# A change to a kernel

A Trainium2 kernel in Tile. Each change is traced through the code before it is run; then its result is given, and at the end why.

## The reference

~~~python
import math
import jax, jax.numpy as jnp
from jax import lax
import numpy as np
D_MODEL = 1024
BATCH = 1
SEQ = 1024
DEPTH = 1
HEAD_DIM = 64
MIX_WIDTH = D_MODEL
ATTN_WIDTH = MIX_WIDTH // 2
FOURIER_WIDTH = MIX_WIDTH - ATTN_WIDTH
N_FOURIER_GROUPS = FOURIER_WIDTH // HEAD_DIM
N_Q_HEADS = ATTN_WIDTH // HEAD_DIM
Q_PER_KV = 4
N_KV_HEADS = N_Q_HEADS // Q_PER_KV
KV_WIDTH = N_KV_HEADS * HEAD_DIM
IN_PROJ_WIDTH = FOURIER_WIDTH + ATTN_WIDTH + 2 * KV_WIDTH
WINDOW = 128
BLOCK = 128
N_BUCKETS = 32
MAX_DISTANCE = 128
N_EXPERTS = 16
CAPACITY_FACTOR = 2
D_EXPERT = 1024
N_ADA = 6
EPS = 1e-6
kernel_name = "hybrid_fourier_window_gqa_ec_moe_block"
def rmsnorm(x, g):
    xf = x.astype(jnp.float32)
    y = xf * lax.rsqrt(jnp.mean(xf * xf, axis=-1, keepdims=True) + EPS)
    return (y * g.astype(jnp.float32)).astype(x.dtype)
def t5_bucket(rel):
    half = N_BUCKETS // 2
    max_exact = half // 2
    ret = jnp.where(rel > 0, half, 0)
    n = jnp.abs(rel)
    nf = jnp.maximum(n, 1).astype(jnp.float32)
    large = max_exact + (jnp.log(nf / max_exact) / math.log(MAX_DISTANCE / max_exact)
                         * (half - max_exact)).astype(jnp.int32)
    large = jnp.minimum(large, half - 1)
    return ret + jnp.where(n < max_exact, n, large)
def fourier_mix(u, w_f, b_f):
    B, S, _ = u.shape
    ug = u.reshape(B, S, N_FOURIER_GROUPS, HEAD_DIM).astype(jnp.float32)
    mixed = jnp.fft.fft2(ug, axes=(1, 3), norm="ortho").real.astype(u.dtype)
    y = jnp.einsum('bsgc,gcd->bsgd', mixed, w_f) + b_f
    return y.reshape(B, S, FOURIER_WIDTH)
def windowed_gqa(q, k, v, rel_bias, sink):
    B, S = q.shape[:2]
    nb = S // BLOCK
    span = BLOCK + 2 * WINDOW
    pad = ((0, 0), (WINDOW, WINDOW), (0, 0), (0, 0))
    kp = jnp.pad(k, pad)
    vp = jnp.pad(v, pad)
    rel = jnp.arange(span)[None, :] - WINDOW - jnp.arange(BLOCK)[:, None]
    bias = rel_bias[t5_bucket(rel)].astype(jnp.float32)
    bias = bias.transpose(2, 0, 1).reshape(N_KV_HEADS, Q_PER_KV, BLOCK, span)
    band = jnp.abs(rel) <= WINDOW
    sink_l = sink.astype(jnp.float32).reshape(N_KV_HEADS, Q_PER_KV, 1, 1)
    scale = HEAD_DIM ** -0.5
    def one_block(i):
        start = i * BLOCK
        qb = lax.dynamic_slice_in_dim(q, start, BLOCK, axis=1)
        kb = lax.dynamic_slice_in_dim(kp, start, span, axis=1)
        vb = lax.dynamic_slice_in_dim(vp, start, span, axis=1)
        kpos = start - WINDOW + jnp.arange(span)
        valid = band & ((kpos >= 0) & (kpos < S))[None, :]
        logits = jnp.einsum('bqkrd,bjkd->bkrqj', qb, kb).astype(jnp.float32) * scale + bias
        logits = jnp.where(valid, logits, -jnp.inf)
        m = jnp.maximum(jnp.max(logits, axis=-1, keepdims=True), sink_l)
        p = jnp.exp(logits - m)
        denom = jnp.sum(p, axis=-1, keepdims=True) + jnp.exp(sink_l - m)
        return jnp.einsum('bkrqj,bjkd->bqkrd', (p / denom).astype(vb.dtype), vb)
    outs = lax.map(one_block, jnp.arange(nb))
    return outs.transpose(1, 0, 2, 3, 4, 5).reshape(B, S, ATTN_WIDTH)
def expert_choice_moe(h, w_router, w_gate, w_up, w_down):
    B, S, D = h.shape
    cap = CAPACITY_FACTOR * S // N_EXPERTS
    aff = jax.nn.softmax(jnp.einsum('bsd,de->bse', h, w_router).astype(jnp.float32), axis=-1)
    g, idx = lax.top_k(aff.transpose(0, 2, 1), cap)
    xin = jax.vmap(lambda hb, ib: hb[ib])(h, idx)
    a = jnp.einsum('becd,edf->becf', xin, w_gate)
    u = jnp.einsum('becd,edf->becf', xin, w_up)
    y = jnp.einsum('becf,efd->becd', jax.nn.silu(a) * u, w_down)
    y = y * g[..., None].astype(y.dtype)
    return jax.vmap(lambda yb, ib: jnp.zeros((S, D), yb.dtype)
                    .at[ib.reshape(-1)].add(yb.reshape(-1, D)))(y, idx)
def setup_inputs(seed: int = 0) -> dict:
    key = jax.random.key(seed)
    ks = jax.random.split(key, 18)
    f32 = jnp.float32
    nrm = lambda k, shape, s: jax.random.normal(k, shape, f32) * s
    L, D = DEPTH, D_MODEL
    return {
        "x": nrm(ks[0], (BATCH, SEQ, D), 1.0),
        "c": nrm(ks[1], (BATCH, D), 1.0),
        "rel_bias": nrm(ks[2], (N_BUCKETS, N_Q_HEADS), 0.5),
        "w_ada": nrm(ks[3], (L, D, N_ADA * D), 0.5 * D ** -0.5),
        "b_ada": nrm(ks[4], (L, N_ADA * D), 0.02),
        "norm_mix_g": 1.0 + nrm(ks[5], (L, D), 0.02),
        "norm_ffn_g": 1.0 + nrm(ks[6], (L, D), 0.02),
        "w_in": nrm(ks[7], (L, D, IN_PROJ_WIDTH), D ** -0.5),
        "w_fourier": nrm(ks[8], (L, N_FOURIER_GROUPS, HEAD_DIM, HEAD_DIM), HEAD_DIM ** -0.5),
        "b_fourier": nrm(ks[9], (L, N_FOURIER_GROUPS, HEAD_DIM), 0.02),
        "q_norm_g": 1.0 + nrm(ks[10], (L, HEAD_DIM), 0.02),
        "k_norm_g": 1.0 + nrm(ks[11], (L, HEAD_DIM), 0.02),
        "sink": nrm(ks[12], (L, N_Q_HEADS), 1.0),
        "w_out": nrm(ks[13], (L, MIX_WIDTH, D), MIX_WIDTH ** -0.5),
        "w_router": nrm(ks[14], (L, D, N_EXPERTS), D ** -0.5),
        "w_gate": nrm(ks[15], (L, N_EXPERTS, D, D_EXPERT), D ** -0.5),
        "w_up": nrm(ks[16], (L, N_EXPERTS, D, D_EXPERT), D ** -0.5),
        "w_down": nrm(ks[17], (L, N_EXPERTS, D_EXPERT, D), D_EXPERT ** -0.5),
    }
def reference(x, c, rel_bias, w_ada, b_ada, norm_mix_g, norm_ffn_g, w_in, w_fourier,
              b_fourier, q_norm_g, k_norm_g, sink, w_out, w_router, w_gate, w_up, w_down):
    B, S, _ = x.shape
    split_cols = [FOURIER_WIDTH, FOURIER_WIDTH + ATTN_WIDTH, FOURIER_WIDTH + ATTN_WIDTH + KV_WIDTH]
    c_act = jax.nn.silu(c)
    for l in range(DEPTH):
        mod = jnp.einsum('bd,de->be', c_act, w_ada[l]) + b_ada[l]
        sh1, sc1, g1, sh2, sc2, g2 = [m[:, None, :] for m in jnp.split(mod, N_ADA, axis=-1)]
        h = rmsnorm(x, norm_mix_g[l]) * (1.0 + sc1) + sh1
        proj = jnp.einsum('bsd,de->bse', h, w_in[l])
        u_f, q, k, v = jnp.split(proj, split_cols, axis=-1)
        q = rmsnorm(q.reshape(B, S, N_KV_HEADS, Q_PER_KV, HEAD_DIM), q_norm_g[l])
        k = rmsnorm(k.reshape(B, S, N_KV_HEADS, HEAD_DIM), k_norm_g[l])
        v = v.reshape(B, S, N_KV_HEADS, HEAD_DIM)
        y_f = fourier_mix(u_f, w_fourier[l], b_fourier[l])
        y_a = windowed_gqa(q, k, v, rel_bias, sink[l])
        mixed = jnp.einsum('bse,ed->bsd', jnp.concatenate([y_f, y_a], axis=-1), w_out[l])
        x = x + g1 * mixed
        h2 = rmsnorm(x, norm_ffn_g[l]) * (1.0 + sc2) + sh2
        x = x + g2 * expert_choice_moe(h2, w_router[l], w_gate[l], w_up[l], w_down[l])
    return x
_drawn_inputs = setup_inputs
def setup_inputs(seed=0):
    import zlib
    import numpy as np
    out = dict(_drawn_inputs(seed))
    spreads = {}
    factors = {'rel_bias': 4.848,
     'b_ada': 3.583,
     'norm_mix_g': 8.0,
     'norm_ffn_g': 8.0,
     'b_fourier': 8.0,
     'q_norm_g': 8.0,
     'k_norm_g': 8.0,
     'sink': 8.0}
    for name, (base, spread) in spreads.items():
        noise = np.random.default_rng([zlib.crc32(name.encode()), seed]).standard_normal(out[name].shape)
        drawn = base * np.exp(spread * noise) if base else spread * noise
        out[name] = __import__('jax').numpy.asarray(drawn.astype(out[name].dtype))
    for name, factor in factors.items():
        out[name] = (out[name] * factor).astype(out[name].dtype)
    return out
~~~

## The kernel

This version passes the check below. Parts that the changes do not touch are left out, as marked.

~~~python
import math
from contextlib import ExitStack
import numpy as np
import concourse.bass as bass
import concourse.tile as tile
from concourse import mybir
from concourse._compat import with_exitstack
F32 = mybir.dt.float32
F32R = mybir.dt.float32r
BF = mybir.dt.bfloat16
I32 = mybir.dt.int32
AF = mybir.ActivationFunctionType
OP = mybir.AluOpType
AX = mybir.AxisListType
D = 1024
S = 1024
NT = 8
KC = 8
HD = 64
NH = 8
NE = 16
CAP = 128
EPS = 1e-6
NEG = -1.0e30
RAW1, RAW2, RAW3 = 3, 3, 4
VR, SB, PB, WB = 4, 10, 2, 4
NSW, RATE0, RATE1, RATE2 = 4, 1.0, 1.2, 1.6
@with_exitstack
def block_kernel(ctx: ExitStack, tc: tile.TileContext, t_in, out, dbg=None):
    nc = tc.nc
    PE, ACT, DVE, POOL, SP = nc.tensor, nc.scalar, nc.vector, nc.gpsimd, nc.sync
    def dump(name, ap):
        if dbg and name in dbg:
            SP.dma_start(dbg[name], ap)
    x = t_in["x"][0]
# ... lines 36 to 39 left out
    def pool(name, bufs=1, space=None, **kw):
        if space is None:
            return tc.tile_pool(name=name, bufs=bufs, reuse_waits="tile", **kw)
        return tc.tile_pool(name=name, bufs=bufs, space=space, **kw)
# ... lines 44 to 47 left out
    def pt(name="pt"):
        return ps.tile([128, 512], F32, name=name, tag="pt", bufs=2)
    def banks(stack, name, **tags):
        p = stack.enter_context(pool(name, space=bass.MemoryType.PSUM))
        return [lambda t=t, n=n: p.tile([128, 512], F32, name=t, tag=t, bufs=n) for t, n in tags.items()]
    def mm3(o, lh, ll, rh, rl, start, stop):
        PE.matmul(o, lh, rh, start=start, stop=False)
        PE.matmul(o, ll, rh, start=False, stop=False)
        PE.matmul(o, lh, rl, start=False, stop=stop)
    def split(hi, lo, src, eng=None):
        ACT.activation(hi, src, AF.Copy)
        (eng or DVE).tensor_tensor(lo, src, hi.bitcast(F32), op=OP.subtract)
    def raw(shape):
        return raw1.tile(shape, F32, name="raw", tag="raw")
    ident = cst.tile([128, 128], F32, name="ident")
    c_t = cst.tile([128, 8], F32, name="c_t")
    c_act = cst.tile([128, 8], F32, name="c_act")
    cols = cst.tile([128, 4, 8], F32, name="cols")
    bshc, bscc, ng1c, bfc = (cols[:, i, :] for i in range(4))
    ones = cst.tile([128, 128], F32, name="ones")
    mhalf = cst.tile([128, 16], F32, name="mhalf")
    G1c = cst.tile([128, 8], F32, name="G1c")
    sh1c = cst.tile([128, 8], F32, name="sh1c")
    aff = cst.tile([128, NT, NE], F32, name="aff")
    SP.dma_start(c_t, t_in["c"].rearrange("b (p j) -> (b p) j", j=8))
    ACT.activation(c_act, c_t, AF.Silu)
    POOL.memset(ones, 1.0)
    POOL.memset(mhalf, -0.5)
    md = dram.tile([4, D], F32, name="md")
    ydf = dram.tile([NT, 128, 4, 128], F32, name="ydf")
    yda = [dram.tile([128, 4, 128], F32, name=f"yda{t}") for t in range(NT)]
    h2d = dram.tile([S, D], F32, name="h2d")
    def mac(acc, u, n, j0):
        for j in range(n):
            w = c_act[:, j0 + j:j0 + j + 1]
            if j0 + j == 0:
                DVE.tensor_scalar(acc, u[:, j, :], w, None, op0=OP.mult)
            else:
                DVE.scalar_tensor_tensor(acc, u[:, j, :], w, acc, op0=OP.mult, op1=OP.add)
    def drain(g):
        for _ in g:
            pass
    def ada_row(acc, br, part, cc):
        col = part * 1024 + cc * 512
        for jh in range(2):
            u = raw([128, 4, 512])
            SP.dma_start(u, w_ada_v[:, jh * 4:jh * 4 + 4, col:col + 512])
            mac(acc, u, 4, jh * 4)
            yield
        yield
        SP.dma_start(br, b_ada[:, col:col + 512])
        p = pt()
        PE.matmul(p[0:1], ones[:, 0:1], acc, start=True, stop=True)
        DVE.tensor_tensor(br, p[0:1], br, op=OP.add)
        SP.dma_start(md[part - 2:part - 1, cc * 512:cc * 512 + 512], br)
    w_ada_v = w_ada.rearrange("(p j) c -> p j c", j=8)
    w_in_v = w_in.rearrange("(k p) c -> p k c", p=128)
    def rms(pool_, src, name, tag, bufs):
        junk = pool_.tile([128, D], BF, name="junk", tag=tag, bufs=bufs)
        ss = pool_.tile([128, 1], F32, name=name + "s", bufs=3)
        ACT.activation(junk, src, AF.Square, accum_out=ss)
        DVE.tensor_scalar(ss, ss, 1.0 / D, EPS, op0=OP.mult, op1=OP.add)
        rs = pool_.tile([128, 1], F32, name=name + "r", bufs=3)
        POOL.tensor_tensor(rs, ss, mhalf[:, 0:1], op=OP.pow)
        return rs
    p_at, p_u, p_a, p_f, p_b, p_c = (ExitStack() for _ in range(6))
    at = p_at.enter_context(pool("at", side="right"))
    ust = p_u.enter_context(pool("ust", side="right"))
    pa, = banks(p_a, "psA", pa=6)
    p1 = p_a.enter_context(pool("p1"))
    khi = at.tile([128, 2, S], F32R, name="khi")
    klo = at.tile([128, 2, S], F32R, name="klo")
    vf = at.tile([128, NT, 128], F32, name="vf")
    qn = [at.tile([128, 512], F32, name=f"qn{t}") for t in range(NT)]
    gg = at.tile([128, 64], F32, name="gg")
    u_n = [ust.tile([128, 512], F32, name=f"un{t}") for t in range(4)]
    u_hi = ust.tile([128, 4, 512], F32, name="u_hi")
    u_n += [u_hi[:, t, :] for t in range(4)]
    w_h, w_l = [], []
    xs = {}
    def stage():
        return p1.tile([128, 1280], F32, name="ws", bufs=2)
    def load_x(t):
        xs[t] = p1.tile([128, D], F32, name="xt", bufs=4)
        SP.dma_start(xs[t], x[t * 128:(t + 1) * 128, :])
    def norm_x(t):
        rs = rms(p1, xs[t], "x", tag="hf", bufs=2)
        ACT.activation(xs[t], xs[t], AF.Copy, scale=rs)
    def load_mod(kc):
        u = raw([128, 8, 2, 128])
        for i, part in enumerate((1, 0)):
            SP.dma_start(u[:, :, i, :], w_ada_v[:, :, part * 1024 + kc * 128:part * 1024 + kc * 128 + 128])
        return u.rearrange("p j a c -> p j (a c)")
    def mod_mac(kc):
        acc = p1.tile([128, 256], F32, name="macc", bufs=2)
        mac(acc, mods.pop(kc), 8, 0)
        return acc
    def mod_cols(kc, acc, work):
        mp = pt()
        for i in range(2):
            PE.matmul(mp[:, 2 * i:2 * i + 2], acc[:, i * 128:i * 128 + 128], ones[:, 0:2], start=True, stop=True)
        work()
        DVE.scalar_tensor_tensor(G1c[:, kc:kc + 1], mp[:, 0:1], bscc[:, kc:kc + 1], ng1c[:, kc:kc + 1],
                                 op0=OP.add, op1=OP.mult)
        DVE.tensor_tensor(sh1c[:, kc:kc + 1], mp[:, 2:3], bshc[:, kc:kc + 1], op=OP.add)
    def chunk(i, kc0, nk):
        tp = pt()
        n = 2 * nk * 128
        for a in range(nk):
            for s_ in range(2):
                PE.transpose(tp[:, (2 * a + s_) * 128:(2 * a + s_ + 1) * 128],
                             xs[2 * i + s_][:, (kc0 + a) * 128:(kc0 + a + 1) * 128], ident)
        hf = p1.tile([128, 512], F32, name="hf", bufs=2)
        hi = p1.tile([128, 4, 128], F32R, name="hh", bufs=3)
        lo = p1.tile([128, 4, 128], F32R, name="hl", bufs=3)
        for a in range(nk):
            kc = kc0 + a
            ACT.activation(hf[:, a * 256:a * 256 + 256], tp[:, a * 256:a * 256 + 256], AF.Identity,
                           scale=G1c[:, kc:kc + 1], bias=sh1c[:, kc:kc + 1])
        split(hi[:, :2 * nk, :].rearrange("p a b -> p (a b)"), lo[:, :2 * nk, :].rearrange("p a b -> p (a b)"),
              hf[:, :n], POOL)
        return hi, lo
    def qknorm(t, kk):
        q_n = qn[t]
        ACT.activation(sq[:, 512:], kk, AF.Square)
        ACT.activation(sq[:, :512], q_n, AF.Square)
        qs = ust.tile([128, 10], F32, name="qs", bufs=2)
        DVE.tensor_reduce(qs, sq.rearrange("p (h d) -> p h d", d=64), axis=AX.X, op=OP.add)
        DVE.tensor_scalar(qs, qs, 1.0 / HD, EPS, op0=OP.mult, op1=OP.add)
        qr = ust.tile([128, 10], F32, name="qr", bufs=2)
        POOL.tensor_tensor(qr, qs, mhalf[:, :10], op=OP.pow)
        yield
        qv = q_n.rearrange("p (h d) -> p h d", d=64)
        DVE.tensor_tensor(qv, qv, qr[:, :8, None].to_broadcast([128, 8, 64]), op=OP.mult)
        kv_ = kk.rearrange("p (h d) -> p h d", d=64)
        DVE.tensor_tensor(kv_, kv_, qr[:, 8:10, None].to_broadcast([128, 2, 64]), op=OP.mult)
        kd = ust.tile([128, 2, 2, 64], F32, name="kd", bufs=2)
        for dup in range(2):
            DVE.tensor_tensor(kd[:, :, dup, :], kv_, gg[:, None, :].to_broadcast([128, 2, 64]), op=OP.mult)
        yield
        p = pt()
        for kv in range(2):
            PE.transpose(p[:, kv * 128:kv * 128 + 128], kd[:, kv].rearrange("p a d -> p (a d)"), ident)
        split(khi[:, :, t * 128:t * 128 + 128], klo[:, :, t * 128:t * 128 + 128],
              p[:, :256].rearrange("p (a b) -> p a b", b=128))
    mods = {0: load_mod(0)}
    stage()
    for n_ in ("hf", "hh", "hl"):
        p1.tile([128, 4, 128], F32 if n_ == "hf" else F32R, name=n_, bufs=2 if n_ == "hf" else 3)
    load_x(0)
    load_x(1)
    rows = p1.tile([32, 128], F32, name="rows")
    SP.dma_start(ident, t_in["k_ident"])
    SP.dma_start(rows[0:16], b_ada[:, 0:2048].rearrange("l (j p) -> (l j) p", p=128))
    SP.dma_start(rows[16:24], t_in["norm_mix_g"].rearrange("l (j p) -> (l j) p", p=128))
    SP.dma_start(rows[24:28], t_in["b_fourier"].rearrange("l (j a) d -> (l j) (a d)", a=2))
    p = pt()
    PE.transpose(p[:, :28], rows[:28], ident[:28, :28])
    DVE.tensor_copy(cols.rearrange("p a b -> p (a b)")[:, :28], p[:, :28])
    DVE.tensor_scalar(bscc, bscc, 1.0, None, op0=OP.add)
    norm_x(0)
    norm_x(1)
    def prep(i, kc, nk):
        if i:
            return chunk(i, kc, nk)
        r = stage()
        SP.dma_start(r, w_in_v[:, kc, :])
        if kc + 2 < 8:
            mods[kc + 2] = load_mod(kc + 2)
        def work():
            ACT.activation(w_h[kc], r, AF.Copy)
            for eng, c0, c1 in ((POOL, 0, 768), (DVE, 768, 1280)):
                eng.tensor_tensor(w_l[kc][:, c0:c1], r[:, c0:c1], w_h[kc][:, c0:c1].bitcast(F32), op=OP.subtract)
        mod_cols(kc, maccs.pop(kc), work)
        c = chunk(i, kc, nk)
        if kc + 1 < 8:
            maccs[kc + 1] = mod_mac(kc + 1)
        return c
    bg, ada = [], []
    def bg_tick(m):
        for g in bg:
            next(g, None)
        if ada:
            next(ada[0], None)
    def ada_all():
        for part in (2, 4, 3, 5):
            for cc in range(2):
                yield from ada_row(racc, br[0:1], part, cc)
    seq = [(0, kc, 1) for kc in range(8)] + [(i, kc, 2) for i in range(1, 4) for kc in (0, 2, 4, 6)]
    mods[1] = load_mod(1)
    maccs = {0: mod_mac(0)}
    w_h = [p1.tile([128, 1280], F32R, name=f"wh{k}") for k in range(8)]
    w_l = [p1.tile([128, 1280], F32R, name=f"wl{k}") for k in range(8)]
    hs_ = prep(*seq[0])
    accs = None
    for m, (i, kc0, nk) in enumerate(seq):
        if m + 1 < len(seq):
            i2, k2, _ = seq[m + 1]
            nxt = prep(*seq[m + 1])
            if i2 < 3 and k2 == (0 if i2 else 6):
                load_x(2 * i2 + 2)
                load_x(2 * i2 + 3)
            if i2 < 3 and k2 == (6 if i2 else 7):
                norm_x(2 * i2 + 2)
                norm_x(2 * i2 + 3)
        if kc0 == 0:
            accs = [[pa(), pa(), pa()] for _ in range(2)]
        if m == 7:
            ws = [stage(), stage()]
            sq, racc = ws[0][:, :640], ws[0][:, 640:1152]
            br = ws[1][:, :512]
        if m == 8:
            rb = p1.tile([32, 8], F32, name="rb")
            SP.dma_start(rb, t_in["rel_bias"])
            oh, brow = racc[0:32], br[0:8]
            SP.dma_start(oh, t_in["k_bucket"])
            SP.dma_start(brow, t_in["k_band"].to_broadcast([8, 512]))
            p = pt()
            PE.matmul(p[:8], rb, oh, start=True, stop=True)
            DVE.tensor_tensor(brow, p[:8], brow, op=OP.add)
            bd = dram.tile([8, 512], F32, name="bd")
            SP.dma_start(bd, brow)
            bd2 = dram.tile([128, 8, 512], F32, name="bd2")
            SP.dma_start(bd2, bd[None, :, :].to_broadcast([128, 8, 512]))
            ada.append(ada_all())
            qg, kg = (p1.tile([128, 64], F32, name=n_) for n_ in ("qg", "kg"))
            SP.dma_start(qg, t_in["q_norm_g"].to_broadcast([128, 64]))
            SP.dma_start(kg, t_in["k_norm_g"].to_broadcast([128, 64]))
            DVE.scalar_tensor_tensor(gg, qg, HD ** -0.5, kg, op0=OP.mult, op1=OP.mult)
        for a in range(nk):
            kc = kc0 + a
            for s_ in range(2):
                lh, ll = hs_[0][:, 2 * a + s_, :], hs_[1][:, 2 * a + s_, :]
                for acc, c0, c1 in zip(accs[s_], (0, 512, 1024), (512, 1024, 1280)):
                    mm3(acc[:, :c1 - c0], lh, ll, w_h[kc][:, c0:c1], w_l[kc][:, c0:c1], kc == 0, kc == 7)
                if kc < 7:
                    bg_tick(2 * kc + s_)
                else:
                    t = 2 * i + s_
                    au, aq, ak = accs[s_]
                    kk = ust.tile([128, 128], F32, name="kk", bufs=2)
                    ACT.activation(u_n[t], au, AF.Copy)
                    DVE.tensor_copy(qn[t], aq)
                    ACT.activation(kk, ak[:, :128], AF.Copy)
                    ACT.activation(vf[:, t, :], ak[:, 128:256], AF.Copy)
                    bg.append(qknorm(t, kk))
        hs_ = nxt
    for g in ada:
        drain(g)
    dfts = [raw([128, 4, 512])]
    r = raw([128, 768])
    dfts += [r[:, 0:512].rearrange("p (j c) -> p j c", j=2), r[:, None, 512:640], r[:, None, 640:768]]
    for i, r in enumerate(dfts):
        SP.dma_start(r, t_in[f"k_dft{i}"].rearrange("(j p) c -> p j c", p=128))
    for g in bg[:-2]:
        drain(g)
    for g in bg[-2:]:
        next(g)
    p_a.close()
    pb = p_b.enter_context(pool("pb"))
    pf = p_f.enter_context(pool("pf", side="right"))
    bias = pb.tile([128, 8, 384], F32, name="bias")
    SP.dma_start(bias, bass.AP(tensor=bd2.tensor, offset=bd2.offset + 127,
                               ap=[[8 * 512 - 1, 128], [512, 8], [1, 384]]))
    sink = pb.tile([128, NH], F32, name="sink")
    SP.dma_start(sink, t_in["sink"].to_broadcast([128, NH]))
    zero = pb.tile([128, 3, 64], F32, name="zero")
    POOL.memset(zero, 0.0)
    vring = [(pb.tile([128, 320], F32R, name=f"vh{i}"), pb.tile([128, 320], F32R, name=f"vl{i}")) for i in range(VR)]
    for hl_ in vring:
        for o in hl_:
            POOL.tensor_copy(bass.AP(tensor=o.tensor, offset=o.offset, ap=[list(o.ap[0]), [128, 3], [1, 64]]), zero)
    vs = [vring[t % VR] for t in range(NT)]
    def hilo(slot, r):
        h = pf.tile([128, 512], F32R, name=f"f{slot}h")
        l = pf.tile([128, 512], F32R, name=f"f{slot}l")
        split(h, l, r)
        return h, l
    def fold(slot, a, b):
        r = pf.tile([128, 512], F32, name="fd", bufs=2)
        DVE.tensor_tensor(r, a, b, op=OP.subtract)
        POOL.tensor_tensor(a, a, b, op=OP.add)
        return hilo(slot, r)
    pj, lgb, ypb = banks(p_b, "psB", pj=2, lg=3, yp=1)
    def vprep(t):
        h, l = vs[t]
        hv, lv = (o[:, 64:320].rearrange("p (a b) -> p a b", b=128)[:, :, 0:64] for o in (h, l))
        split(hv, lv, vf[:, t, :].rearrange("p (a b) -> p a b", b=64))
    st = {}
    def fourier():
        dh, dl, p1 = [], [], []
        for i, (rows, wid) in enumerate(((512, 512), (256, 256), (128, 128), (128, 128))):
            n = rows // 128
            r = dfts[i]
            h = pf.tile([128, n, wid], F32R, name=f"dh{i}")
            l = pf.tile([128, n, wid], F32R, name=f"dl{i}")
            dh.append(h)
            dl.append(l)
            for j in range(n):
                split(h[:, j], l[:, j], r[:, j])
                if i == 0:
                    st[0, j] = fold(j, u_n[j], u_n[j + 4])
                    yield
        for half in range(2):
            b1s = [pj(), pj()]
            for j in range(4):
                h, l = st[0, j]
                for k in range(2):
                    cc = 2 * half + k
                    mm3(b1s[k], h[:, cc * 128:cc * 128 + 128], l[:, cc * 128:cc * 128 + 128], dh[0][:, j, :],
                        dl[0][:, j, :], j == 0, j == 3)
                yield
            for x in ("h", "l"):
                p1.append(pf.tile([128, 2, 512], F32R, name=f"p1{x}{half}", tag=f"d{x}0" if half else f"p1{x}"))
            for k in range(2):
                split(p1[-2][:, k], p1[-1][:, k], b1s[k])
                yield
        cs = pf.tile([128, 2, 128], F32, name="cs")
        SP.dma_start(cs, t_in["k_cs"].rearrange("a p c -> p a c"))
        wf = pf.tile([128, 4, 128], F32, name="wf")
        POOL.memset(wf, 0.0)
        for g in range(8):
            o = (g % 2) * 64
            SP.dma_start(wf[o:o + 64, g // 2, o:o + 64], t_in["w_fourier"][0, g])
        Af = pf.tile([128, 4, 128], F32, name="Af")
        ABh = pf.tile([128, 2, 4, 128], F32R, name="ABh")
        ABl = pf.tile([128, 2, 4, 128], F32R, name="ABl")
        p512 = pf.tile([128, 4, 2], F32, name="p512")
        zero2 = pf.tile([128, 2], F32, name="zero2")
        POOL.memset(zero2, 0.0)
        for j in range(2):
            st[1, j] = fold(j, u_n[j], u_n[j + 2])
        yield
        st[2, 0] = fold(2, u_n[0], u_n[1])
        st[3, 0] = hilo(3, u_n[0])
        yield
        for i in range(2):
            p = pj()
            for cc in range(4):
                PE.matmul(p[:, cc * 128:cc * 128 + 128], cs[:, i, :], wf[:, cc, :], start=True, stop=True)
            p = p.rearrange("p (a b) -> p a b", b=128)
            if i == 0:
                DVE.tensor_copy(Af, p)
            split(ABh[:, i], ABl[:, i], p)
            yield
        for cc in range(4):
            b2 = pj()
# ... lines 395 to 400 left out
            ph_ = pf.tile([128, 2, 256], F32R, name="p2h", bufs=1)
            pl_ = pf.tile([128, 2, 256], F32R, name="p2l", bufs=1)
# ... lines 403 to 434 left out
    def span(t):
        return [b for b in (t - 1, t, t + 1) if 0 <= b < NT]
    def qprep(t, kv):
        pq = pt()
        for hp in range(2):
            PE.transpose(pq[:, hp * 128:hp * 128 + 128], qn[t][:, (kv * 2 + hp) * 128:(kv * 2 + hp + 1) * 128], ident)
        qk = pb.tile([128, 2, 2, 128], F32R, name="qk", bufs=2)
        pqv = pq[:, :256].rearrange("p (a b) -> p a b", b=128)
        for par in range(2):
            hi_r = slice(par * 64, par * 64 + 64)
            lo_r = slice(64 - par * 64, 128 - par * 64)
            ACT.activation(qk[hi_r, :, par, :], pqv[hi_r], AF.Copy)
            DVE.tensor_tensor(qk[lo_r, :, par, :], pqv[hi_r], qk[hi_r, :, par, :].bitcast(F32), op=OP.subtract)
        qks[t, kv] = qk
    def front(t, kv):
# ... lines 450 to 454 left out
        m = pb.tile([128, 4], F32, name="m", bufs=4)
        negm = pb.tile([128, 4], F32, name="negm", bufs=4)
        den = pb.tile([128, 4], F32, name="den", bufs=4)
        es = pb.tile([128, 4], F32, name="es", bufs=4)
        rin = pb.tile([128, 4], F32, name="rin", bufs=4)
        sk = sink[:, kv * 4:kv * 4 + 4]
        sbs = []
        for i in range(4):
# ... lines 463 to 465 left out
            sb = pb.tile([128, 384], F32, name="sb", bufs=SB)
# ... lines 467 to 472 left out
        DVE.tensor_tensor(es, sk, m, op=OP.subtract)
# ... lines 474 to 478 left out
        DVE.tensor_tensor(den, den, es, op=OP.add)
# ... lines 480 to 484 left out
    def back(t, kv):
# ... lines 486 to 488 left out
        def flip_p(bi):
            pp = pt()
            for s_, i in enumerate((0, 2, 1, 3)):
                PE.transpose(pp[:, s_ * 128:s_ * 128 + 128], sbs[i][:, bi * 128:bi * 128 + 128], ident)
            ph_ = pb.tile([128, 512], F32R, name="pth", bufs=PB)
            pl_ = pb.tile([128, 512], F32R, name="ptl", bufs=PB)
            split(ph_, pl_, pp)
            return ph_, pl_
# ... lines 497 to 509 left out
        if po is None:
            ya = pb.tile([128, 2, 128], F32, name="ya", bufs=2)
# ... lines 512 to 518 left out
    def ysplit(t, kv):
        h = p3.tile([128, 2, 128], F32R, name="yah", bufs=3)
        l = p3.tile([128, 2, 128], F32R, name="yal", bufs=3)
        return h, l
    def load_x2(t):
        xh = raw([128, 2, D])
        SP.dma_start(xh[:, 0], x[t * 128:(t + 1) * 128, :])
        yt = at.tile([128, 4, 128], F32, name="yt", tag="qn0")
        SP.dma_start(yt, ydf[t])
        yh = p3.tile([128, 4, 128], F32R, name="yh", bufs=2)
        yl = p3.tile([128, 4, 128], F32R, name="yl", bufs=2)
        split(yh, yl, yt)
        xts[t] = xh, yh, yl
    def oproj(t):
# ... lines 533 to 538 left out
        for kv in range(2):
            hl_ = ydone[t, kv]
            if hl_ is None:
                ya = p3.tile([128, 2, 128], F32, name="yb", bufs=1)
                SP.dma_start(ya, yda[t][:, kv * 2:kv * 2 + 2, :])
                hl_ = ysplit(t, kv)
                split(hl_[0], hl_[1], ya)
            lhs += [(hl_[0][:, k, :], hl_[1][:, k, :]) for k in range(2)]
        bk = pj if t < NT - 2 else lgb
        for hf in range(2):
            cs_ = slice(hf * 512, hf * 512 + 512)
            o = bk()
            for kc in range(8):
                mm3(o, lhs[kc][0], lhs[kc][1], wo_h[kc // 2][:, kc % 2, cs_], wo_l[kc // 2][:, kc % 2, cs_],
                    kc == 0, kc == 7)
                if hf and kc == 2 and t + 1 < NT:
                    load_x2(t + 1)
                yield
            DVE.tensor_tensor(x2[:, cs_], o, x2[:, cs_], op=OP.add)
            if hf == 0 and t >= 1:
                yield from tail(t - 1)
        SP.dma_start(out2[rows, :], x2)
        rs = rms(at, x2, "o", "qn1", 1)
        DVE.scalar_tensor_tensor(h2, x2, rs, G2_r, op0=OP.mult, op1=OP.mult)
        POOL.tensor_tensor(h2, h2, sh2_r, op=OP.add)
        SP.dma_start(h2d[rows, :], h2)
        h2s[t] = h2
    def tail(t):
        h2 = h2s.pop(t)
        h2T = p3.tile([128, 8, 128], F32, name="h2T", bufs=1)
        for b in range(2):
            p = pt()
            for k in range(4):
                PE.transpose(p[:, k * 128:k * 128 + 128], h2[:, (4 * b + k) * 128:(4 * b + k + 1) * 128], ident)
            ACT.activation(h2T[:, 4 * b:4 * b + 4].rearrange("p a b -> p (a b)"), p, AF.Copy)
            yield
        pl_ = pt()
        for kc in range(8):
            PE.matmul(pl_[:16, :128], wr[:, kc, :], h2T[:, kc, :], start=(kc == 0), stop=(kc == 7))
            if kc % 4 == 3:
                yield
        lgT = p3.tile([16, 128], F32, name="lgT", bufs=2)
        ACT.activation(lgT, pl_[:16, :128], AF.Copy)
        pq = pt()
        PE.transpose(pq[:, :16], lgT, ident[:16, :16])
        mx = p3.tile([128, 1], F32, name="mx", bufs=2)
        DVE.tensor_reduce(mx, pq[:, :16], axis=AX.X, op=OP.max, negate=True)
        sm = p3.tile([128, 1], F32, name="sm", bufs=2)
        ex = p3.tile([128, 16], F32, name="ex", bufs=2)
        ACT.activation(ex, pq[:, :16], AF.Exp, bias=mx, accum_out=sm)
        rsm = p3.tile([128, 1], F32, name="rsm", bufs=2)
        DVE.reciprocal(rsm, sm)
        DVE.tensor_scalar(aff[:, t, :], ex, rsm, None, op0=OP.mult)
    def wo_split():
        for k in range(4):
            for j in range(2):
                r = wo_raw[k][:, j]
                if k == 3:
                    DVE.tensor_tensor(r, r, g1_r, op=OP.mult)
                split(wo_h[k][:, j], wo_l[k][:, j], r, POOL if k == 1 else DVE)
                yield
            if k == 0:
                wo_raw.append(raw([128, 2, D]))
                SP.dma_start(wo_raw[3], wo_v[:, 6:8, :])
        load_x2(0)
        ng2 = raw([128, D])
        SP.dma_start(ng2, t_in["norm_ffn_g"].to_broadcast([128, D]))
        DVE.scalar_tensor_tensor(G2_r, G2_r, 1.0, ng2, op0=OP.add, op1=OP.mult)
        yield from filler2()
    def filler2():
        rate[0] = RATE2
        for t in range(NT):
            yield from oproj(t)
        yield from tail(NT - 1)
    debt, rate = [0.0], [RATE1]
    def tick():
        debt[0] += rate[0]
        while debt[0] >= 1.0:
            debt[0] -= 1.0
            next(fill[0], None)
    ydone, h2s, xts = {}, {}, {}
    fr, qks = {}, {}
    po, p3 = None, None
    units = [(t, kv) for t in range(NT) for kv in range(2)]
    fill = [fourier()]
    vprep(0)
    vprep(1)
    qprep(*units[0])
    lateq = bg[-2:]
    for n in range(len(units) + 2):
        if n == 1:
            wo_v = w_out.rearrange("(k p) c -> p k c", p=128)
# ... lines 631 to 633 left out
            g1_r = [pf.tile([128, 512], F32, name=f"g1_{h}") for h in range(2)]
            for h in range(2):
                SP.dma_start(g1_r[h], md[0:1, h * 512:h * 512 + 512].to_broadcast([128, 512]))
        if n == NSW:
            drain(fill[0])
# ... lines 639 to 643 left out
            g1_r = p3.tile([128, D], F32, name="g1_r", tag="h2T", bufs=1)
            SP.dma_start(g1_r, md[0:1, :].to_broadcast([128, D]))
            sh2_r, G2_r = (p3.tile([128, D], F32, name=n_) for n_ in ("sh2_r", "G2_r"))
            wr = p3.tile([128, 8, NE], F32, name="wr")
            for i, r in enumerate((sh2_r, G2_r)):
                SP.dma_start(r, md[i + 1:i + 2, :].to_broadcast([128, D]))
            for k in range(4):
                wo_h.append(po.tile([128, 2, D], F32R, name=f"woh{k}"))
                wo_l.append(po.tile([128, 2, D], F32R, name=f"wol{k}"))
            fill, rate = [wo_split()], [RATE0]
            SP.dma_start(wr, t_in["w_router"][0].rearrange("(k p) e -> p k e", p=128))
        fg = front(*units[n]) if n < len(units) else iter(())
        bg = back(*units[n - 2]) if n >= 2 else iter(())
        next(fg, None)
        next(bg, None)
        next(fg, None)
        next(bg, None)
        next(bg, None)
        drain(fg)
        for g in lateq:
            next(g, None)
        if n + 1 < len(units):
            qprep(*units[n + 1])
            tick()
        drain(bg)
        if NSW - 3 <= n < NSW:
            k = n - NSW + 3
            for h in range(2):
                v = wo_raw[k][:, :, h * 512:h * 512 + 512]
                POOL.tensor_tensor(v, v, g1_r[h][:, None, :].to_broadcast([128, 2, 512]), op=OP.mult)
        if n % 2 and n // 2 + 2 < NT:
            vprep(n // 2 + 2)
    drain(fill[0])
# ... lines 677 to 681 left out
    rt = ctx.enter_context(pool("rt"))
    pa, = banks(ctx, "psM", pa=6)
    g2_r = rt.tile([128, D], F32, name="g2_r")
    SP.dma_start(g2_r, md[3:4, :].to_broadcast([128, D]))
    tri = rt.tile([128, 128], BF, name="tri")
    tri_f = rt.tile([128, 2, 128], F32, name="tri_f")
# ... lines 688 to 690 left out
    ones_b = rt.tile([128, 128], BF, name="ones_b")
    POOL.memset(ones_b, 1.0)
    affT = rt.tile([128, 128], F32, name="affT")
    p = pt()
    PE.transpose(p[:, :128], aff.rearrange("p t e -> p (t e)"), ident)
    ACT.activation(affT, p[:, :128], AF.Copy)
    srt = rt.tile([128, 128], F32, name="srt")
# ... lines 698 to 701 left out
    def bitonic(a, n, name):
        cur = a
        for st_ in (64, 32, 16, 8, 4, 2, 1):
            nx = rt.tile([n, 128], F32, name=name, tag=name, bufs=2)
            cv = cur.rearrange("p (g two s) -> p g two s", two=2, s=st_)
            nv = nx.rearrange("p (g two s) -> p g two s", two=2, s=st_)
            DVE.tensor_tensor(nv[:, :, 0, :], cv[:, :, 0, :], cv[:, :, 1, :], op=OP.max)
            DVE.tensor_tensor(nv[:, :, 1, :], cv[:, :, 0, :], cv[:, :, 1, :], op=OP.min)
            cur = nx
        return cur
    def merge(a, n, name):
        b = rt.tile([n, 128], F32, name=name + "b")
        DVE.tensor_copy(b, a[n:2 * n, ::-1])
        r = rt.tile([n, 128], F32, name=name + "m")
        DVE.tensor_tensor(r, a[:n, :], b, op=OP.max)
        return r
    s2 = bitonic(merge(srt, 64, "m1"), 64, "b1")
    s3 = bitonic(merge(s2, 32, "m2"), 32, "b2")
    p = pt()
    PE.matmul(p[:16, :128], ident[0:32, 16:32], s3, start=True, stop=True)
    mfin = rt.tile([16, 128], F32, name="mfin")
    DVE.tensor_tensor(mfin, s3[:16, :], p[:16, 127::-1], op=OP.max)
    thr = rt.tile([16, 1], F32, name="thr")
    DVE.tensor_reduce(thr, mfin, axis=AX.X, op=OP.min)
    dg = rt.tile([16, 16], F32, name="dg")
# ... lines 727 to 729 left out
    thb = rt.tile([128, NE], F32, name="thb")
    DVE.tensor_copy(thb, p[:, :16])
    ge = rt.tile([128, 16, NE], BF, name="ge")
# ... lines 733 to 736 left out
    for i, sh in enumerate((1, 2, 4, 8)):
        nx = rt.tile([128, 16, NE], BF, name=f"cum{i}")
# ... lines 739 to 744 left out
    pos1 = rt.tile([128, 16, NE], F32, name="pos1")
    DVE.scalar_tensor_tensor(pos1.rearrange("p a e -> p (a e)"), p[:, :256], 1.0, ge.rearrange("p a e -> p (a e)"),
                             op0=OP.add, op1=OP.mult)
    pos = rt.tile([128, NT, NE], F32, name="pos")
    DVE.tensor_tensor(pos, pos1[:, 0:8, :], pos1[:, 8:16, :], op=OP.add)
    dump("pos", pos)
    aux = rt.tile([128, NT, NE, 6], BF, name="aux")
    SP_aux = rt.tile([128, NT, 2], F32, name="auxf")
    SP.dma_start(SP_aux, t_in["k_tok"])
    DVE.tensor_copy(aux[:, :, :, 0:2], SP_aux[:, :, None, :].to_broadcast([128, NT, NE, 2]))
    r1 = rt.tile([128, NT, NE], F32, name="r1")
# ... lines 756 to 764 left out
    def unit(src, u):
        n_unit[0] += 1
        i = n_unit[0] % (RAW1 + RAW2 + RAW3)
        rp = raw1 if i < RAW1 else raw3 if i < RAW1 + RAW3 else raw2
        r = rp.tile([128, 2, D], F32, name="raw", tag="raw")
        SP.dma_start(r, src.rearrange("(k p) c -> p k c", p=128)[:, 2 * u:2 * u + 2, :])
        h = wk.tile([128, 2, D], F32R, name="wh", bufs=WB)
        l = wk.tile([128, 2, D], F32R, name="wl", bufs=WB)
        split(h, l, r)
        return h, l
    def product(acc, xh, xl, src, u):
        wh, wl = unit(src, u)
        for k in range(2):
            kc = 2 * u + k
            for hf in range(2):
                cs_ = slice(hf * 512, hf * 512 + 512)
                mm3(acc[hf], xh[:, kc, :], xl[:, kc, :], wh[:, k, cs_], wl[:, k, cs_], kc == 0, kc == 7)
    def gather(e):
        oneh = wk.tile([128, NT, 128], BF, name="oneh", bufs=1)
# ... lines 784 to 788 left out
        ax = wk.tile([128, 6], F32, name="ax", bufs=2)
        DVE.tensor_copy(ax, p[:, :6])
        idx = wk.tile([128, 1], I32, name="idx", bufs=4)
        DVE.tensor_tensor(idx, ax[:, 0:1], ax[:, 1:2], op=OP.add)
        gt = wk.tile([128, 2], F32, name="gt", bufs=4)
        DVE.tensor_tensor(gt[:, 0:1], ax[:, 3:4], ax[:, 4:5], op=OP.add)
        DVE.tensor_tensor(gt[:, 1:2], gt[:, 0:1], ax[:, 2:3], op=OP.add)
        xe = wk.tile([128, D], F32, name="xe", bufs=2)
        POOL.indirect_dma_start(out=xe, out_offset=None, in_=h2d,
                                in_offset=bass.IndirectOffsetOnAxis(ap=idx[:, :1], axis=0))
        return idx, gt[:, 1:2], xe
    def flip(src, name, bufs):
        h = wk.tile([128, 8, 128], F32R, name=name + "h", bufs=bufs)
        l = wk.tile([128, 8, 128], F32R, name=name + "l", bufs=bufs)
        for b in range(2):
            p = pt()
            for k in range(4):
                PE.transpose(p[:, k * 128:k * 128 + 128], src[:, (4 * b + k) * 128:(4 * b + k + 1) * 128], ident)
            split(h[:, 4 * b:4 * b + 4], l[:, 4 * b:4 * b + 4], p.rearrange("p (a b) -> p a b", b=128))
        return h, l
    def put(e, hT):
        o = [pa(), pa()]
        for u in range(4):
            product(o, hT[0], hT[1], w_down[e], u)
        idx, gate, _ = gs[e]
        ys = wk.tile([128, D], F32, name="ys", bufs=1)
        for hf in range(2):
            cs_ = slice(hf * 512, hf * 512 + 512)
            DVE.scalar_tensor_tensor(ys[:, cs_], o[hf], gate, g2_r[:, cs_], op0=OP.mult, op1=OP.mult)
        POOL.indirect_dma_start(out=out2, out_offset=bass.IndirectOffsetOnAxis(ap=idx[:, :1], axis=0),
                                in_=ys, in_offset=None, compute_op=OP.add)
# ... lines 820 to 822 left out
    for e in range(NE + 1):
# ... lines 824 to 835 left out
        hs = wk.tile([128, D], F32, name="hs", bufs=1)
        for hf in range(2):
# ... lines 838 to 843 left out
        for hf in range(2):
# ... lines 845 to 847 left out
def _bucket(rel):
    n = np.abs(rel)
    nf = np.maximum(n, 1).astype(np.float32)
    large = 8 + (np.log(nf / np.float32(8)) / np.float32(math.log(16.0)) * np.float32(8)).astype(np.int32)
    large = np.minimum(large, 15)
    return np.where(rel > 0, 16, 0) + np.where(n < 8, n, large)
# ... lines 854 to 856 left out
    def dft(rows, ks):
        ang = (s[:rows, None] * np.asarray(ks)[None, :]) % 1024 * (2 * np.pi / 1024)
        return np.concatenate([np.cos(ang), np.sin(ang)], axis=1)
# ... lines 860 to 885 left out
_INS = ["x", "c", "rel_bias", "w_ada", "b_ada", "norm_mix_g", "norm_ffn_g", "w_in", "w_fourier", "b_fourier",
        "q_norm_g", "k_norm_g", "sink", "w_out", "w_router", "w_gate", "w_up", "w_down"]
def kernel(**inputs):
# ... lines 889 to 892 left out
    for name, a in [(n, inputs[n]) for n in _INS] + list(constants().items()):
        a = np.ascontiguousarray(a)
        arrays[f"in_{name}_dram"] = a
        t_in[name] = nc.dram_tensor(f"in_{name}_dram", a.shape, mybir.dt.from_np(a.dtype), kind="ExternalInput").ap()
    out = nc.dram_tensor("out_0_dram", (1, S, D), F32, kind="ExternalOutput").ap()
# ... lines 898 to 902 left out
~~~

## The check

Each version is built for the chip and then run in the instruction-level simulator with its race detector on. The run must end, and the outputs must be finite and agree with the reference within bounds. A version can fail by a data race, a semaphore race, a deadlock, NaN or inf, wrong values, a read of memory that it has not written, or a refusal by the build. The simulator fills memory that was never written with NaN and refuses most reads of bytes that still belong to an earlier tile. Tile gives a tile its slot at its first write; tiles of one tag take their slots in the order in which the code first writes them, while other ready work may be reordered; a deadlock over slots is found when the kernel is built.

## Change 1, to the kernel above

~~~diff
--- before.py
+++ after.py
@@ -87,16 +87,16 @@
     def drain(g):
         for _ in g:
             pass
-    def ada_row(acc, br, part, cc):
+    def ada_row(acc, br, px, part, cc):
         col = part * 1024 + cc * 512
         for jh in range(2):
             u = raw([128, 4, 512])
             SP.dma_start(u, w_ada_v[:, jh * 4:jh * 4 + 4, col:col + 512])
-            mac(acc, u, 4, jh * 4)
-            yield
-        yield
+            for j in (0, 2):
+                mac(acc, u[:, j:j + 2], 2, jh * 4 + j)
+                yield
         SP.dma_start(br, b_ada[:, col:col + 512])
-        p = pt()
+        p = px()
         PE.matmul(p[0:1], ones[:, 0:1], acc, start=True, stop=True)
         DVE.tensor_tensor(br, p[0:1], br, op=OP.add)
         SP.dma_start(md[part - 2:part - 1, cc * 512:cc * 512 + 512], br)
@@ -113,7 +113,7 @@
     p_at, p_u, p_a, p_f, p_b, p_c = (ExitStack() for _ in range(6))
     at = p_at.enter_context(pool("at", side="right"))
     ust = p_u.enter_context(pool("ust", side="right"))
-    pa, = banks(p_a, "psA", pa=6)
+    pu, pv, px = banks(p_a, "psA", pu=4, pv=1, px=1)
     p1 = p_a.enter_context(pool("p1"))
     khi = at.tile([128, 2, S], F32R, name="khi")
     klo = at.tile([128, 2, S], F32R, name="klo")
@@ -150,23 +150,24 @@
         DVE.scalar_tensor_tensor(G1c[:, kc:kc + 1], mp[:, 0:1], bscc[:, kc:kc + 1], ng1c[:, kc:kc + 1],
                                  op0=OP.add, op1=OP.mult)
         DVE.tensor_tensor(sh1c[:, kc:kc + 1], mp[:, 2:3], bshc[:, kc:kc + 1], op=OP.add)
-    def chunk(i, kc0, nk):
+    def chunk(ts, kc0, nk):
         tp = pt()
-        n = 2 * nk * 128
+        w = len(ts) * 128
+        n = nk * w
         for a in range(nk):
-            for s_ in range(2):
-                PE.transpose(tp[:, (2 * a + s_) * 128:(2 * a + s_ + 1) * 128],
-                             xs[2 * i + s_][:, (kc0 + a) * 128:(kc0 + a + 1) * 128], ident)
+            for s_, t in enumerate(ts):
+                PE.transpose(tp[:, a * w + s_ * 128:a * w + s_ * 128 + 128],
+                             xs[t][:, (kc0 + a) * 128:(kc0 + a + 1) * 128], ident)
         hf = p1.tile([128, 512], F32, name="hf", bufs=2)
-        hi = p1.tile([128, 4, 128], F32R, name="hh", bufs=3)
-        lo = p1.tile([128, 4, 128], F32R, name="hl", bufs=3)
+        hi = p1.tile([128, 512], F32R, name="hh", bufs=3)
+        lo = p1.tile([128, 512], F32R, name="hl", bufs=3)
         for a in range(nk):
             kc = kc0 + a
-            ACT.activation(hf[:, a * 256:a * 256 + 256], tp[:, a * 256:a * 256 + 256], AF.Identity,
-                           scale=G1c[:, kc:kc + 1], bias=sh1c[:, kc:kc + 1])
-        split(hi[:, :2 * nk, :].rearrange("p a b -> p (a b)"), lo[:, :2 * nk, :].rearrange("p a b -> p (a b)"),
-              hf[:, :n], POOL)
+            ACT.activation(hf[:, a * w:a * w + w], tp[:, a * w:a * w + w], AF.Identity, scale=G1c[:, kc:kc + 1],
+                           bias=sh1c[:, kc:kc + 1])
+        split(hi[:, :n], lo[:, :n], hf[:, :n], POOL)
         return hi, lo
+    px_ = [px]
     def qknorm(t, kk):
         q_n = qn[t]
         ACT.activation(sq[:, 512:], kk, AF.Square)
@@ -178,14 +179,14 @@
         POOL.tensor_tensor(qr, qs, mhalf[:, :10], op=OP.pow)
         yield
         qv = q_n.rearrange("p (h d) -> p h d", d=64)
-        DVE.tensor_tensor(qv, qv, qr[:, :8, None].to_broadcast([128, 8, 64]), op=OP.mult)
+        POOL.tensor_tensor(qv, qv, qr[:, :8, None].to_broadcast([128, 8, 64]), op=OP.mult)
         kv_ = kk.rearrange("p (h d) -> p h d", d=64)
-        DVE.tensor_tensor(kv_, kv_, qr[:, 8:10, None].to_broadcast([128, 2, 64]), op=OP.mult)
+        POOL.tensor_tensor(kv_, kv_, qr[:, 8:10, None].to_broadcast([128, 2, 64]), op=OP.mult)
         kd = ust.tile([128, 2, 2, 64], F32, name="kd", bufs=2)
         for dup in range(2):
-            DVE.tensor_tensor(kd[:, :, dup, :], kv_, gg[:, None, :].to_broadcast([128, 2, 64]), op=OP.mult)
+            POOL.tensor_tensor(kd[:, :, dup, :], kv_, gg[:, None, :].to_broadcast([128, 2, 64]), op=OP.mult)
         yield
-        p = pt()
+        p = px_[0]()
         for kv in range(2):
             PE.transpose(p[:, kv * 128:kv * 128 + 128], kd[:, kv].rearrange("p a d -> p (a d)"), ident)
         split(khi[:, :, t * 128:t * 128 + 128], klo[:, :, t * 128:t * 128 + 128],
@@ -193,7 +194,7 @@
     mods = {0: load_mod(0)}
     stage()
     for n_ in ("hf", "hh", "hl"):
-        p1.tile([128, 4, 128], F32 if n_ == "hf" else F32R, name=n_, bufs=2 if n_ == "hf" else 3)
+        p1.tile([128, 512], F32 if n_ == "hf" else F32R, name=n_, bufs=2 if n_ == "hf" else 3)
     load_x(0)
     load_x(1)
     rows = p1.tile([32, 128], F32, name="rows")
@@ -207,9 +208,9 @@
     DVE.tensor_scalar(bscc, bscc, 1.0, None, op0=OP.add)
     norm_x(0)
     norm_x(1)
-    def prep(i, kc, nk):
-        if i:
-            return chunk(i, kc, nk)
+    def prep(ts, kc, nk):
+        if nk > 1:
+            return chunk(ts, kc, nk)
         r = stage()
         SP.dma_start(r, w_in_v[:, kc, :])
         if kc + 2 < 8:
@@ -219,12 +220,12 @@
             for eng, c0, c1 in ((POOL, 0, 768), (DVE, 768, 1280)):
                 eng.tensor_tensor(w_l[kc][:, c0:c1], r[:, c0:c1], w_h[kc][:, c0:c1].bitcast(F32), op=OP.subtract)
         mod_cols(kc, maccs.pop(kc), work)
-        c = chunk(i, kc, nk)
+        c = chunk(ts, kc, nk)
         if kc + 1 < 8:
             maccs[kc + 1] = mod_mac(kc + 1)
         return c
     bg, ada = [], []
-    def bg_tick(m):
+    def bg_tick():
         for g in bg:
             next(g, None)
         if ada:
@@ -232,26 +233,29 @@
     def ada_all():
         for part in (2, 4, 3, 5):
             for cc in range(2):
-                yield from ada_row(racc, br[0:1], part, cc)
-    seq = [(0, kc, 1) for kc in range(8)] + [(i, kc, 2) for i in range(1, 4) for kc in (0, 2, 4, 6)]
+                yield from ada_row(racc, br[0:1], px, part, cc)
+    seq = [((0, 1), kc, 1) for kc in range(8)] + [((t,), kc, 4) for t in range(2, NT) for kc in (0, 4)]
     mods[1] = load_mod(1)
     maccs = {0: mod_mac(0)}
     w_h = [p1.tile([128, 1280], F32R, name=f"wh{k}") for k in range(8)]
     w_l = [p1.tile([128, 1280], F32R, name=f"wl{k}") for k in range(8)]
     hs_ = prep(*seq[0])
     accs = None
-    for m, (i, kc0, nk) in enumerate(seq):
+    for m, (ts, kc0, nk) in enumerate(seq):
         if m + 1 < len(seq):
-            i2, k2, _ = seq[m + 1]
             nxt = prep(*seq[m + 1])
-            if i2 < 3 and k2 == (0 if i2 else 6):
-                load_x(2 * i2 + 2)
-                load_x(2 * i2 + 3)
-            if i2 < 3 and k2 == (6 if i2 else 7):
-                norm_x(2 * i2 + 2)
-                norm_x(2 * i2 + 3)
+        if m == 6:
+            load_x(2)
+            load_x(3)
+        if m == 7:
+            norm_x(2)
+        if m >= 8 and kc0 == 0:
+            if ts[0] + 2 < NT:
+                load_x(ts[0] + 2)
+            if ts[0] + 1 < NT:
+                norm_x(ts[0] + 1)
         if kc0 == 0:
-            accs = [[pa(), pa(), pa()] for _ in range(2)]
+            accs = [[pu(), pu(), (pv, px)[s_]()] for s_ in range(len(ts))]
         if m == 7:
             ws = [stage(), stage()]
             sq, racc = ws[0][:, :640], ws[0][:, 640:1152]
@@ -276,14 +280,14 @@
             DVE.scalar_tensor_tensor(gg, qg, HD ** -0.5, kg, op0=OP.mult, op1=OP.mult)
         for a in range(nk):
             kc = kc0 + a
-            for s_ in range(2):
-                lh, ll = hs_[0][:, 2 * a + s_, :], hs_[1][:, 2 * a + s_, :]
+            for s_, t in enumerate(ts):
+                o = (a * len(ts) + s_) * 128
+                lh, ll = (h[:, o:o + 128] for h in hs_)
                 for acc, c0, c1 in zip(accs[s_], (0, 512, 1024), (512, 1024, 1280)):
                     mm3(acc[:, :c1 - c0], lh, ll, w_h[kc][:, c0:c1], w_l[kc][:, c0:c1], kc == 0, kc == 7)
-                if kc < 7:
-                    bg_tick(2 * kc + s_)
-                else:
-                    t = 2 * i + s_
+                if m >= 8:
+                    bg_tick()
+                if kc == 7:
                     au, aq, ak = accs[s_]
                     kk = ust.tile([128, 128], F32, name="kk", bufs=2)
                     ACT.activation(u_n[t], au, AF.Copy)
@@ -299,11 +303,12 @@
     dfts += [r[:, 0:512].rearrange("p (j c) -> p j c", j=2), r[:, None, 512:640], r[:, None, 640:768]]
     for i, r in enumerate(dfts):
         SP.dma_start(r, t_in[f"k_dft{i}"].rearrange("(j p) c -> p j c", p=128))
-    for g in bg[:-2]:
+    for g in bg[:-1]:
         drain(g)
-    for g in bg[-2:]:
+    for g in bg[-1:]:
         next(g)
     p_a.close()
+    px_[0] = pt
     pb = p_b.enter_context(pool("pb"))
     pf = p_f.enter_context(pool("pf", side="right"))
     bias = pb.tile([128, 8, 384], F32, name="bias")
@@ -624,7 +629,7 @@
     vprep(0)
     vprep(1)
     qprep(*units[0])
-    lateq = bg[-2:]
+    lateq = bg[-1:]
     for n in range(len(units) + 2):
         if n == 1:
             wo_v = w_out.rearrange("(k p) c -> p k c", p=128)
~~~

### Trace

1. Hunks in order.
- `ada_row` gains `px`, does its mac in four pieces of two with four yields, and takes its bank from `px()`.
- The `psA` pool becomes `pu=4, pv=1, px=1` instead of `pa=6`.
- `chunk` takes a tuple of token tiles. `hh` and `hl` become flat `[128, 512]`, with row stride `w = len(ts) * 128`.
- `qknorm` moves three products from DVE to POOL and takes its bank from `px_[0]()`.
- The warm-up tiles, `prep` and `bg_tick` take the new shapes and arguments.
- `seq` becomes eight steps on tiles (0, 1), then two steps per tile for 2..7.
- `load_x` and `norm_x` move to conditions on `m`, `ts` and `kc0`.
- `accs` holds one triple per tile in `ts`. Matmul slices are computed by `o`, and ticks start at `m >= 8`.
- The tail keeps one late generator, `bg[-1:]`, instead of two, and `px_[0] = pt` is set after `p_a.close()`.

2. `ada_row` arithmetic. For jh=0 the calls are `mac(acc, u[:, 0:2], 2, 0)` and `mac(acc, u[:, 2:4], 2, 2)`; for jh=1 the bases are 4 and 6. Inside, `w` is column `j0 + j`, so 0..7 appear once each. Only `j0 + j == 0` takes the plain multiply, so `acc` starts fresh for every row. There are 8 rows at 4 yields, 32 in all. Ticks run for m=8..19, four `a` each, which gives 48. The generator ends inside the loop, and the later `drain` finds nothing left.

3. PSUM banks. `pt` holds 2, and `pu` + `pv` + `px` hold 6, 8 in total as before. At m=0, `accs` takes four `pu`, one `pv` (s_=0) and one `px` (s_=1). They are held through m=7, since `kc0 == 0` recurs only at m=8. From m=8 a tile takes two `pu` and `pv`.

Can `px` deadlock while it is an accumulator? Its other users are `ada_row` and `qknorm`, and both are advanced only by `bg_tick()`, guarded by `if m >= 8`. The copies of `ak` into `kk` and `vf` at m=7 end the accumulator's use before that. After that, each `px` tile is written by PE and read by DVE or ACT with no dependency on a later `px` tile, so the single slot cycles. `pv` has the same shape: t=3's first write waits for t=2's ACT copies, which wait on finished matmuls and, for `kk`, on the slot of an earlier `kk`.

4. `chunk` layout. With ts=(0,1), nk=1: w=256, n=256, and transposes go to columns 0 and 128. With ts=(2,), nk=4: w=128, n=512, at columns 0, 128, 256, 384. The reader uses `o = (a * len(ts) + s_) * 128`: 0 and 128 in the first case, 0..384 in the second. These match. Each `a` uses its own `G1c` and `sh1c` column over `w` columns. The full 512 columns are one bank.

5. `qknorm` on POOL. Operands are `qn`, `qr`, `kk`, `kd` and `gg`, all SBUF tiles. The Trainium skill says GpSimd has no PSUM access, and none of these is in PSUM. The PSUM tile `p` is still read by ACT and DVE in `split`. `gg` is written in the m==8 block, before the first tick. Tiles 0 and 1 enter `bg` at m=7 and advance together, needing two `kk`, `kd`, `qs` and `qr` each; the buffers are 2. Tile 2's `kk` comes at m=9, by when the first two are finished.

6. Scratch from the stages. `sq`, `racc` and `br` come from `ws` at m=7. The last `stage()` use by `prep` was kc=7, called at m=6, and seq[8] has nk=4 and returns before `stage()`. `sq` is fully written (512 + 128 columns) before the reduce.

7. The tail. Tile 7's generator is appended after the last tick, so it has had none. `next(g)` runs it past its `sq` use, before `p_a.close()`. The remaining segments run at n=0 and n=1 with `pt`. Tile 6 is drained earlier with the `px` bank still open. No use after close is found. Left-out lines 639-643 come at n=4, after both segments.

8. Norm timing. Question: does each `chunk` read `xs[t]` after `norm_x(t)`? The loop body calls `nxt = prep(*seq[m + 1])` first, and the load and norm conditions follow it.
- Tile 3 is first read by seq[10], prepared at m=9. `norm_x(3)` is at m=8 (ts=(2,), kc0=0), so it is normalised.
- Tile 4 is first read by seq[12], prepared at m=11. `load_x(4)` is at m=8 and `norm_x(4)` at m=10, so it is normalised.
- Tile 7 is first read by seq[18], prepared at m=17, with `norm_x(7)` at m=16 and its load at m=14.
- Tile 2 is first read by seq[8] = ((2,), 0, 4), which is prepared at m=7. The line `if m == 7: norm_x(2)` comes after that call in the same iteration. `load_x(2)` at m=6 has filled the bytes.

So the transposes of tile 2, kc=0..3, come in program order before `ACT.activation(xs[t], xs[t], AF.Copy, scale=rs)`. They read raw x. The dependency tracking orders the in-place scale after those reads as a write-after-read, so there is no race; the order simply preserves the wrong value. The old code keyed on `k2` of the next step: for k2 == 7 that was m=6, before seq[8] was prepared.

9. Effect. For tokens 256..383, channels 0..511 of h use x instead of x * rs, while 512..1023 (seq[9], prepared at m=8) use the normalised value. For standard normal rows of 1024, the root mean square departs from 1 by about 2.2 percent per token, more for the extremes. The `norm_mix_g` factor of 8 enlarges h. The error enters u_f, which the sequence DFT spreads over all tokens, and also v; q and k are renormalised over heads, but the mix of the two channel halves is still off. It then moves the residual and h2, and through h2 the router affinities. The top-128 choice per expert is discrete, so near-threshold tokens can swap and change whole expert contributions. The values stay finite. The exact bound is not printed, but the kernel's three-term split products show that it works near fp32 accuracy.

10. Remaining places. The slot of `xs[0]`, reused by `load_x(4)` at m=8, was last read by the chunk prepared at m=6. The `hf` tag is shared by the norm scratch and the chunks with two buffers, and each is consumed in turn.

11. Weighing. Banks, slots, layouts and the tail all close. One fault stands and is certain on every schedule: `prep(*seq[8])` reads `xs[2]` before `norm_x(2)`. The forecast is a run that ends with finite but wrong values. The doubt that remains is whether a deviation of a few percent in part of one tile could stay inside the bounds.

Verdict before the run: it gives wrong values (chance of passing: 9 in 100).

### Result

The version gave wrong values.

~~~text
output 0 (1, 1024, 1024): relative error 7.104e-02 (under 2e-2 is asked for); farthest at (0, 376, 27): 46.94724655151367 for -43.91363525390625
~~~

## Trying a fix

Step 8 found this fault: `prep(*seq[8])` at m=7 reads `xs[2]` before `norm_x(2)`. The message's relative error 7.104e-02 has its farthest element at token 376, inside tile 2 (256..383). The norm has to precede that call, after `load_x(2)` at m=6.

~~~diff
--- before.py
+++ after.py
@@ -248,5 +248,4 @@
             load_x(2)
             load_x(3)
-        if m == 7:
             norm_x(2)
         if m >= 8 and kc0 == 0:
~~~

With `norm_x(2)` at m=6, all eight channel blocks of tile 2 are transposed after scaling; tiles 3 to 7 already are. No tile is added: the four `xt` slots still hold 0 to 3, and the norm's `hf` scratch only comes one step earlier in a tag of two buffers. The wait on the load stays tracked. A second value fault hidden by the first remains the main risk, though the other layouts and banks close. Chance of passing: 93 in 100.

The patched version passed the check.

The run confirms that `norm_x(2)` issued at m=6 is enough for the check; the patched version was not run on a chip. The patch cures the fault and keeps every other line of the change. It gives up the one step between `load_x(2)` and the norm, which now stand in the same step. It does not show that a swapped expert choice caused the error's size. Tiles 3 to 7 need no such mend.

## Why change 1 failed

The deciding rule is that Tile keeps program order between dependent accesses, so an in-place update must be issued before the read that needs it. The passing kernel keyed on `k2`, the next step's first channel block, equal to 7, which gave `norm_x(2)` at m = 6. A chip would be harmed too, since the emitted program itself computes the wrong values.

The trace in hindsight. The forecast was right, by the true cause; step 8 decided it. Step 3's "advanced only by `bg_tick()`" holds inside the loop alone, since the tail's `next(g)` advances tile 7's generator too, as step 7 uses. Recounted: 12 steps of four ticks give 48 against 32 yields; tile 7 is first prepared at m=17 after its norm at m=16; 1/sqrt(2048) is about 2.2 percent.

The result settles step 11's doubt whether the deviation could stay inside the bounds: it did not. Step 9's path through swapped experts remains likely, not shown. Step 7 met left-out lines 639-643 but placed them only at n=4, after both late segments. No second fault was named, and the patched version, which moves only `norm_x(2)`, passed.

To carry over. When a software pipeline's load and in-place normalise steps are moved to new loop indices, check for each tile, the first one after the warm-up above all, that the normalise is issued before the prefetching call that reads the tile.
